# A change to a kernel

A Trainium2 kernel in Tile for eight cores. Each change is traced through the code before it is run; then its result is given, and at the end why.

## The inputs

From the reference program:

~~~python
D_MODEL = 1024
BATCH = 1
SEQ = 2048
DEPTH = 1
N_META = 16
GRID_W = 64
HEAD_DIM = 128
N_Q_HEADS = 4
N_KV_HEADS = 2
Q_GROUP = N_Q_HEADS // N_KV_HEADS
ATTN_W = N_Q_HEADS * HEAD_DIM
KV_W = N_KV_HEADS * HEAD_DIM
N_FOURIER_GROUPS = 4
FOURIER_GROUP_W = 128
FOURIER_W = N_FOURIER_GROUPS * FOURIER_GROUP_W
MIX_W = ATTN_W + FOURIER_W
IN_PROJ_W = ATTN_W + 2 * KV_W + FOURIER_W
D_FF = 4 * D_MODEL
Q_BLOCK = 128
ROPE_THETA = 10000.0
ROPE_AXIS_DIM = HEAD_DIM // 2
RMS_EPS = 1e-6
kernel_name = 'hymba_axial_gqa_fnet_encoder_block'
_drawn_inputs = setup_float32
def setup_float32(seed: int = 0) -> dict:
    key = jax.random.key(0)
    ks = jax.random.split(key, 16)
    f32 = jnp.float32
    def gain(k, shape):
        return 1.0 + 0.02 * jax.random.normal(k, shape, f32)
    x = jax.random.normal(ks[0], (BATCH, SEQ, D_MODEL), f32)
    meta_tokens = jax.random.normal(ks[1], (N_META, D_MODEL), f32)
    g_mix = gain(ks[2], (DEPTH, D_MODEL))
    w_in = jax.random.normal(ks[3], (DEPTH, D_MODEL, IN_PROJ_W), f32) * D_MODEL ** -0.5
    g_q = gain(ks[4], (DEPTH, HEAD_DIM))
    g_k = gain(ks[5], (DEPTH, HEAD_DIM))
    w_fourier = jax.random.normal(ks[6], (DEPTH, N_FOURIER_GROUPS, FOURIER_GROUP_W, FOURIER_GROUP_W), f32) * FOURIER_GROUP_W ** -0.5
    g_attn_out = gain(ks[7], (DEPTH, ATTN_W))
    g_fourier_out = gain(ks[8], (DEPTH, FOURIER_W))
    w_out = jax.random.normal(ks[9], (DEPTH, MIX_W, D_MODEL), f32) * MIX_W ** -0.5
    g_mlp = gain(ks[10], (DEPTH, D_MODEL))
    w_up = jax.random.normal(ks[11], (DEPTH, D_MODEL, D_FF), f32) * D_MODEL ** -0.5
    w_down = jax.random.normal(ks[12], (DEPTH, D_FF, D_MODEL), f32) * D_FF ** -0.5
    g_final = gain(ks[13], (D_MODEL,))
    return {'x': x, 'meta_tokens': meta_tokens, 'g_mix': g_mix, 'w_in': w_in, 'g_q': g_q, 'g_k': g_k,
            'w_fourier': w_fourier, 'g_attn_out': g_attn_out, 'g_fourier_out': g_fourier_out, 'w_out': w_out,
            'g_mlp': g_mlp, 'w_up': w_up, 'w_down': w_down, 'g_final': g_final}
def setup_float32(seed=0):
    import zlib
    import numpy as np
    out = dict(_drawn_inputs(seed))
    spreads = {}
    factors = {'g_q': 5.227,
     'g_k': 4.577,
     'g_attn_out': 5.432,
     'g_fourier_out': 5.578,
     'g_mlp': 3.862,
     'g_final': 2.742}
    for name, (base, spread) in spreads.items():
        noise = np.random.default_rng([zlib.crc32(name.encode()), seed]).standard_normal(out[name].shape)
        drawn = base * np.exp(spread * noise) if base else spread * noise
        out[name] = __import__('jax').numpy.asarray(drawn.astype(out[name].dtype))
    for name, factor in factors.items():
        out[name] = (out[name] * factor).astype(out[name].dtype)
    return out
def setup_inputs():
    return {k: jnp.asarray(v).astype(jnp.bfloat16) for k, v in setup_float32(0).items()}
~~~

## The kernel

This version passes the check below.

~~~python
import math
import numpy as np
import concourse.bass as bass
from concourse import mybir
from concourse.replica_groups import CoreAddress, get_dma_mask_from_physical, logical_to_physical_core_id
BF = mybir.dt.bfloat16
F16 = mybir.dt.float16
F32 = mybir.dt.float32
AF = mybir.ActivationFunctionType
OP = mybir.AluOpType
AX = mybir.AxisListType
L = 2064
NM = 16
TOK = 256
EPS = 1e-6
KB = 1024
def input_shard_spec():
    return {
        "x": (None, ("core_a", "core_b", "hbm"), None),
        "w_fourier": (None, ("core_a", "core_b"), None, None),
    }
def _route(src, dst):
    s_, d_ = logical_to_physical_core_id(src), logical_to_physical_core_id(dst)
    a = CoreAddress.from_physical(d_)
    return (a.rid, a.pnc), get_dma_mask_from_physical(s_, d_)
def _rope_tables():
    inv = 10000.0 ** (-np.arange(0, 64, 2, dtype=np.float64) / 64)
    def tab(row, col):
        ar = inv[:, None] * row[None, :]
        ac = inv[:, None] * col[None, :]
        ang = np.concatenate([ar, ar, ac, ac], 0)
        return np.cos(ang), np.sin(ang)
    mc, ms = tab(np.full((NM,), -1.0), np.arange(NM, dtype=np.float64))
    real = np.zeros((8, 128, 2, TOK), np.float16)
    for c in range(8):
        t = np.arange(TOK) + c * TOK
        cc, ss = tab((t // 64).astype(np.float64), (t % 64).astype(np.float64))
        real[c, :, 0], real[c, :, 1] = cc, ss
    meta = np.stack([mc, ms], 1).astype(np.float16)
    return real, meta
def _dft_tables():
    main = np.zeros((2, 128, 2, 2, 4, 264))
    left = np.zeros((2, 5, 2, 2, 264))
    l = np.arange(517)
    wt = np.ones(517)
    wt[0] = wt[516] = 0.5
    for h in range(2):
        for par in range(2):
            k = 512 * h + 2 * np.arange(264) + par
            ang = 2 * np.pi * ((l[:, None] * k[None, :]) % L) / L
            for a, f in ((0, np.cos), (1, np.sin)):
                m = f(ang) * wt[:, None]
                main[h, :, a, par] = m[:512].reshape(4, 128, 264).transpose(1, 0, 2)
                left[h, :, a, par] = m[512:]
    return main.astype(np.float16).reshape(2, 128, 4224), left.astype(np.float16).reshape(2, 5, 1056)
def _small_consts():
    n = np.arange(128)
    ident = np.eye(128)
    R = np.zeros((128, 128))
    for d in range(128):
        if (d % 64) < 32:
            R[d + 32, d] = -1.0
        else:
            R[d - 32, d] = 1.0
    ang = 2 * np.pi * np.outer(n, n) / 128
    s = 1.0 / math.sqrt(128.0)
    return np.concatenate([ident, R, np.cos(ang) * s, np.sin(ang) * s], 1).astype(np.float16)
def kernel(tc, ins, outs):
    nc = tc.nc
    E = mybir.EngineType
    with tc.manual_schedule(engines={E.PE, E.SP, E.Pool}):
        _body(tc, nc, ins, outs)
def _body(tc, nc, ins, outs):
    real_tab, meta_tab = _rope_tables()
    d_rope = nc.inline_tensor(real_tab.reshape(8, 128, 2 * TOK), name="rope_real")
    cst_np = np.concatenate([_small_consts(), meta_tab.reshape(128, 32)], 1)
    d_cst = nc.inline_tensor(np.ascontiguousarray(cst_np), name="small_cst")
    dft_main, dft_left = _dft_tables()
    d_dft = nc.inline_tensor(dft_main, name="dft_main")
    d_dfl = nc.inline_tensor(dft_left, name="dft_left")
    def after(inst, dep):
        tc.add_manual_dep(
            inst.ins, dep.ins.name,
            mybir.DependencyInfo(mybir.DependencyClass.Sync, mybir.DependencyReason.DATA),
            reason="paced load")
    x_d = ins["x"][0]
    w_in = ins["w_in"][0].rearrange("(k p) c -> p k c", p=128)
    w_up = ins["w_up"][0].rearrange("(k p) f -> p k f", p=128)
    w_dn = ins["w_down"][0].rearrange("(c t p) d -> c p t d", p=128, t=4)
    w_o = ins["w_out"][0].rearrange("(k p) d -> p k d", p=128)
    out_d = outs[0][0].rearrange("(r b p) d -> b p r d", b=2, p=128)
    GR = [list(range(8))]
    SC = 1.0 / math.sqrt(128.0)
    with tc.sbuf_pool(name="main", bufs=1) as pool, \
            tc.psum_pool(name="ps", bufs=1) as psp, \
            nc.allow_low_precision(reason="fp16/bf16 operands with fp32 accumulation"):
        def T(off, shape, dt, name):
            return pool.tile(shape, dt, name=name, tag=name, offset=int(off))
        def P(bank, shape, dt, name, off=0):
            return psp.tile(shape, dt, name=name, tag=name, offset=int(bank * 2048 + off))
        wup = [T(i * 8 * KB, [128, 8, 512], BF, f"wup{i}") for i in range(8)]
        wkv = T(64 * KB, [128, 8, 512], BF, "wkv")
        wu = T(72 * KB, [128, 8, 512], BF, "wu")
        wq = T(80 * KB, [128, 8, 512], BF, "wq")
        dft = T(88 * KB, [128, 2, 2, 4, 264], F16, "dft")
        dfl = T(88 * KB + 8448, [5, 2, 2, 264], F16, "dfl")
        fe = T(99 * KB, [128, 1034], F16, "fe")
        fo = T(99 * KB + 2080, [128, 1034], F16, "fo")
        kva = [T(107 * KB + b * 8256, [128, 8, 516], F16, f"kva{b}") for b in range(2)]
        usend = T(123.5 * KB, [128, 8, 256], F16, "usend")
        um = T(127.5 * KB, [128, 16], F16, "um")
        B2 = 144 * KB
        ulr = T(B2, [128, 2048], F16, "ulr")
        tt = T(B2 + 4160, [128, 2, 2, 4, 128], F16, "tt")
        ttl = T(B2 + 8256, [5, 2, 2, 128], F16, "ttl")
        xT = T(B2 + 9280, [128, 8, 272], F16, "xT")
        B3 = 160 * KB
        xfq = [T(B3 + b * 4128, [128, 4, 257], F32, f"xf{b}") for b in range(2)]
        xb = T(B3 + 8256, [128, 2, 1024], BF, "xb")
        B3b = B3 + 8256 + 4096
        kvm = [T(B3b + b * 1056, [128, 516], F16, f"kvm{b}") for b in range(2)]
        QT = T(B3b + 2112, [128, 4, 256], F16, "QT")
        B4 = B3b + 2112 + 2048
        ysend = T(B4, [128, 8, 256], F16, "ysend")
        yall = T(B4 + 4 * KB, [128, 8, 256], F16, "yall")
        PT = [T(B4 + 8 * KB + i * 2 * KB, [128, 2, 512], BF, f"PT{i}") for i in range(4)]
        aT = T(B4 + 16 * KB, [128, 4, 256], F16, "aT")
        yT = T(B4 + 18 * KB, [128, 4, 256], F16, "yT")
        B5 = B4 + 20 * KB
        cst = T(B5, [128, 544], F16, "cst")
        tabs = T(B5 + 1088, [128, 2, 272], F16, "tabs")
        idb = T(B5 + 2176, [128, 128], BF, "idb")
        onb = T(B5 + 2432, [128, 128], BF, "onb")
        gst = T(B5 + 2688, [16, 128], BF, "gst")
        gT = T(B5 + 2944, [128, 26], F32, "gT")
        wf = T(B5 + 3072, [128, 128], BF, "wf")
        AB = T(B5 + 3328, [128, 2, 128], F16, "AB")
        gfin = T(B5 + 3840, [128, 1024], BF, "gfin")
        kmeta = T(B5 + 5888, [128, 2, 16], F16, "kmeta")
        gsq = T(B5 + 5952, [128, 2], BF, "gsq")
        sm = T(B5 + 5984, [128, 64], F32, "sm")
        vmeta = T(B5 + 6240, [16, 2, 130], F16, "vmeta")
        xm = T(B5 + 6784, [16, 1024], BF, "xm")
        oall = T(B5 + 8832, [128, 4, 2, 128], F16, "oall")
        ob_ = [oall[:, :, b, :] for b in range(2)]
        jk = T(123.5 * KB, [128, 512], BF, "jk")
        gst1 = T(B5 + 11008, [8, 128], BF, "gst1")
        gqk = T(B5 + 11264, [2, 128], BF, "gqk")
        flg = T(B5 + 10880, [128, 16], F32, "flg")
        flgb = T(B5 + 10944, [128, 1], BF, "flgb")
        flgi = T(B5 + 10976, [1, 1], mybir.dt.int32, "flgi")
        B6 = 128 * KB
        junk = T(B6 + 7 * KB + 512, [128, 1024], BF, "junk")
        hn = T(B6 + 2 * KB, [128, 2, 1024], F16, "hn")
        hnm = T(B6 + 6 * KB, [16, 1024], F16, "hnm")
        ident = cst[:, 0:128]
        Rm = cst[:, 128:256]
        Cc = cst[:, 256:384]
        Sc = cst[:, 384:512]
        xv = x_d.rearrange("(b p) d -> p b d", p=128)
        nc.sync.dma_start(out=xb[:, 0], in_=xv[:, 0])
        nc.scalar.dma_start(out=xb[:, 1], in_=xv[:, 1])
        nc.gpsimd.dma_start(out=xm[:], in_=ins["meta_tokens"][:, :])
        nc.sync.dma_start(out=gst1[0:8, :], in_=ins["g_mix"][0].rearrange("(k p) -> k p", p=128))
        nc.sync.dma_start(out=cst[:, 0:128], in_=d_cst[:, 0:128])
        nc.sync.dma_start(out=wkv[:, :, 0:256], in_=w_in[:, :, 512:768])
        nc.gpsimd.dma_start(out=gqk[0:1, :], in_=ins["g_q"][:, :])
        nc.gpsimd.dma_start(out=gqk[1:2, :], in_=ins["g_k"][:, :])
        nc.sync.dma_start(out=wkv[:, :, 256:512], in_=w_in[:, :, 768:1024])
        nc.sync.dma_start(out=cst[:, 128:544], in_=d_cst[:, 128:544])
        pid = nc.sync.partition_id()
        nc.sync.dma_start(out=tabs[:, :, 0:256], in_=d_rope[bass.ds(pid, 1), :, :].rearrange("o p (a t) -> p (o a) t", a=2))
        for q in range(2):
            nc.sync.dma_start(out=wq[:, 4 * q:4 * q + 4, :], in_=w_in[:, 4 * q:4 * q + 4, 0:512])
        nc.gpsimd.dma_start(out=gst[0:4, :], in_=ins["g_attn_out"][0].rearrange("(k p) -> k p", p=128))
        nc.gpsimd.dma_start(out=gst[4:8, :], in_=ins["g_fourier_out"][0].rearrange("(k p) -> k p", p=128))
        nc.gpsimd.dma_start(out=gst[8:16, :], in_=ins["g_mlp"][0].rearrange("(k p) -> k p", p=128))
        for q in range(2):
            nc.sync.dma_start(out=wu[:, 4 * q:4 * q + 4, :], in_=w_in[:, 4 * q:4 * q + 4, 1024:1536])
        nc.sync.dma_start(out=wf[:], in_=ins["w_fourier"][0, 0])
        pid_v = nc.vector.partition_id()
        pid_t = nc.tensor.partition_id()
        nc.vector.memset(sm[:], 0.0)
        epsT = sm[:, 63:64]
        nc.vector.memset(epsT, EPS)
        nc.scalar.activation(sm[:, 62:63], epsT, AF.Abs_reciprocal_sqrt, bias=epsT, scale=1.0)
        warm = T(B6, [128, 512], BF, "warm")
        nc.vector.memset(onb[:], 1.0)
        nc.vector.memset(warm[:], 0.0)
        pw = P(5, [128, 512], F32, "pw")
        for _ in range(7):
            nc.tensor.matmul(pw[:], onb[:], warm[:], start=True, stop=True)
        for b in range(2):
            nc.vector.memset(kvm[b][:, 256:516].rearrange("p (a f) -> p a f", f=130)[:, :, 128:130], 1.0)
        nc.vector.memset(vmeta[:, :, 128:130], 1.0)
        nc.vector.tensor_copy(out=idb[:], in_=ident)
        def rstd(dst, ss, n, p=128):
            nc.scalar.activation(dst, ss, AF.Abs_reciprocal_sqrt, bias=epsT[0:p], scale=1.0 / n)
        for b in range(2):
            nc.scalar.activation(junk[:], xb[:, b, :], AF.Square, accum_out=sm[:, b:b + 1])
            rstd(sm[:, 4 + b:5 + b], sm[:, b:b + 1], 1024)
            nc.vector.tensor_scalar(out=hn[:, b, :], in0=xb[:, b, :], scalar1=sm[:, 4 + b:5 + b], scalar2=None, op0=OP.mult)
        pg = P(7, [128, 8], BF, "pg")
        nc.tensor.transpose(pg[:], gst1[:], idb[0:8, 0:8])
        nc.vector.tensor_copy(out=gT[:, 0:8], in_=pg[:])
        g_mix, g_q, g_k = gT[:, 0:8], gT[:, 8:9], gT[:, 9:10]
        g_at, g_fo, g_ml = gT[:, 10:14], gT[:, 14:18], gT[:, 18:26]
        nc.scalar.activation(junk[0:16], xm[:], AF.Square, accum_out=sm[0:16, 2:3])
        rstd(sm[0:16, 6:7], sm[0:16, 2:3], 1024, 16)
        nc.vector.tensor_scalar(out=hnm[:], in0=xm[:], scalar1=sm[0:16, 6:7], scalar2=None, op0=OP.mult)
        for b in range(2):
            px = P(b, [128, 8, 128], F16, f"px{b}")
            for k in range(8):
                nc.tensor.transpose(px[:, k, :], hn[:, b, k * 128:(k + 1) * 128], ident)
            for q in range(2):
                ks = slice(4 * q, 4 * q + 4)
                nc.vector.tensor_tensor(out=xT[:, ks, b * 128:128 + b * 128], in0=px[:, ks, :],
                                        in1=g_mix[:, ks].unsqueeze(2).to_broadcast([128, 4, 128]), op=OP.mult)
        pxm = P(6, [128, 8, 16], F16, "pxm")
        def meta_transpose():
            for k in range(8):
                nc.tensor.transpose(pxm[:, k, :], hnm[:, k * 128:(k + 1) * 128], ident[0:16, 0:16])
            nc.vector.tensor_tensor(out=xT[:, :, 256:272], in0=pxm[:],
                                    in1=g_mix.unsqueeze(2).to_broadcast([128, 8, 16]), op=OP.mult)
        nshift = sm[:, 10:11]
        def shift_of_gains():
            pgq = P(7, [128, 2], BF, "pgq")
            nc.tensor.transpose(pgq[:], gqk[:], idb[0:2, 0:2])
            nc.vector.tensor_copy(out=gT[:, 8:10], in_=pgq[:])
            nc.vector.tensor_tensor(out=gsq[:], in0=gT[:, 8:10], in1=gT[:, 8:10], op=OP.mult)
        def shift_of_gains2():
            pgs = P(7, [128, 2], F32, "pgs")
            nc.tensor.matmul(pgs[:], onb[:], gsq[:], start=True, stop=True)
            nc.vector.memset(sm[:, 11:12], 0.5)
            nc.vector.tensor_copy(out=sm[:, 8:10], in_=pgs[:])
            nc.vector.tensor_scalar(out=nshift, in0=sm[:, 8:9], scalar1=sm[:, 9:10], scalar2=1.0 / (128.0 * 128.0), op0=OP.mult, op1=OP.mult)
            nc.gpsimd.tensor_tensor(out=nshift, in0=nshift, in1=sm[:, 11:12], op=OP.pow)
            nc.vector.tensor_scalar(out=nshift, in0=nshift, scalar1=-4.0, scalar2=None, op0=OP.mult)
        rhs_ = {}
        rope_end = {}
        def queue_behind(inst, dep):
            tc.add_manual_dep(inst.ins, dep.ins.name,
                              mybir.DependencyInfo(mybir.DependencyClass.NoSync, mybir.DependencyReason.DATA),
                              reason="queue order")
        def st_(n):
            return 4 * n
        def rope_a(pp, n, g, idx, base):
            qg = T(base, [128, 2, n], F16, f"qg{idx}")
            sq = T(base + st_(n), [128, 2, n], BF, f"sq{idx}")
            nc.scalar.activation(sq[:], pp[:], AF.Square)
            nc.scalar.activation(qg[:], pp[:], AF.Copy, scale=g)
            return qg, sq, base
        def rope_b(st, n, tab, outs_, idx, pr, ps):
            qg, sq, base = st
            rh = T(base + 2 * st_(n), [128, 2, n], F16, f"rh{idx}")
            rhs_[idx] = rh
            t2 = T(base + 3 * st_(n), [128, 2, n], F16, f"t2{idx}")
            for j in range(2):
                nc.tensor.matmul(ps[:, j, :], onb[:], sq[:, j, :], start=True, stop=True)
            for j in range(2):
                nc.tensor.matmul(pr[:, j, :], Rm, qg[:, j, :], start=True, stop=True)
            nc.scalar.activation(rh[:], ps[:], AF.Abs_reciprocal_sqrt, bias=epsT, scale=1.0 / 128)
            cosb = tab[:, 0:1, :].to_broadcast([128, 2, n])
            sinb = tab[:, 1:2, :].to_broadcast([128, 2, n])
            nc.vector.tensor_tensor(out=t2[:], in0=pr[:], in1=sinb, op=OP.mult)
            nc.vector.tensor_tensor(out=qg[:], in0=qg[:], in1=cosb, op=OP.mult)
            nc.vector.tensor_tensor(out=qg[:], in0=qg[:], in1=t2[:], op=OP.add)
            for o_, sl in outs_:
                rope_end[idx] = nc.vector.tensor_tensor(out=o_, in0=qg[:, :, sl], in1=rh[:, :, sl], op=OP.mult)
        ka = {}
        def kproj(b):
            n = 128 + 16 * b
            pk = P(2 + b, [128, 2, n], F32, f"pk{b}")
            for j in range(2):
                for k in range(8):
                    nc.tensor.matmul(pk[:, j, :], wkv[:, k, j * 128:(j + 1) * 128], xT[:, k, b * 128:b * 128 + n],
                                     start=(k == 0), stop=(k == 7))
            ka[b] = rope_a(pk, n, g_k, b, B6 + 10 * KB + b * 2 * KB)
        def vproj(b):
            pv = P(4 + b, [128, 256], F32, f"pv{b}")
            for k in range(8):
                nc.tensor.matmul(pv[:], xT[:, k, b * 128:128 + b * 128], wkv[:, k, 256:512],
                                 start=(k == 0), stop=(k == 7))
            nc.scalar.activation(kvm[b][:, 256:516].rearrange("p (a f) -> p a f", f=130)[:, :, 0:128], pv[:].rearrange("p (j d) -> p j d", j=2), AF.Copy)
        def krope(b):
            kb_ = kvm[b][:, 0:256].rearrange("p (j t) -> p j t", j=2)
            if b == 0:
                kp = P(6, [128, 2, 2, 128], F32, "kp0")
                rope_b(ka[0], 128, tabs[:, :, 0:128], [(kb_, slice(0, 128))], 0, kp[:, 0], kp[:, 1])
            else:
                pr = P(7, [128, 2, 144], F32, "kpr1")
                ps = P(2, [128, 2, 144], F32, "kps1")
                rope_b(ka[1], 144, tabs[:, :, 128:272], [(kb_, slice(0, 128)), (kmeta[:], slice(128, 144))], 1, pr, ps)
        pu = [P(2 + q, [128, 2, 256], F32, f"pu{q}") for q in range(2)]
        us = usend[:].rearrange("p (g h) t -> p g h t", h=2)
        def uproj(g, ks=range(8)):
            for k in ks:
                nc.tensor.matmul(pu[g // 2][:, g % 2, :], wu[:, k, g * 128:(g + 1) * 128], xT[:, k, 0:256],
                                 start=(k == 0), stop=(k == 7))
        def u_out(q):
            gs = slice(2 * q, 2 * q + 2)
            queue_behind(nc.vector.tensor_copy(out=us[:, gs, 0, :], in_=pu[q][:]), rope_end[3])
            nc.vector.tensor_copy(out=us[:, gs, 1, :], in_=us[:, gs, 0, :])
        q_st = {}
        def qproj(q, between=None):
            pq = P(q, [128, 2, 256], F32, f"pq{q}")
            for j in range(2):
                h = 2 * q + j
                if j == 1 and between is not None:
                    between()
                for k in range(8):
                    nc.tensor.matmul(pq[:, j, :], wq[:, k, h * 128:(h + 1) * 128], xT[:, k, 0:256],
                                     start=(k == 0), stop=(k == 7))
            q_st[q] = rope_a(pq, 256, g_q, 2 + q, q * 4 * KB)
        def qrope(q):
            pr = P(4 + 2 * q, [128, 2, 256], F32, f"qpr{q}")
            ps = P(5 + 2 * q, [128, 2, 256], F32, f"qps{q}")
            rope_b(q_st[q], 256, tabs[:, :, 0:256], [(QT[:, 2 * q:2 * q + 2, :], slice(0, 256))], 2 + q, pr, ps)
        shift_of_gains()
        nc.vector.tensor_copy(out=tabs[:, :, 256:272], in_=cst[:, 512:544].rearrange("p (a t) -> p a t", a=2))
        kproj(0)
        meta_transpose()
        vproj(0)
        krope(0)
        kproj(1)
        shift_of_gains2()
        vproj(1)
        qproj(0, lambda: krope(1))
        qproj(1)
        pvm = P(3, [16, 256], F32, "pvm")
        for k in range(8):
            nc.tensor.matmul(pvm[:], xT[:, k, 256:272], wkv[:, k, 256:512], start=(k == 0), stop=(k == 7))
        nc.scalar.activation(vmeta[:, :, 0:128], pvm[:].rearrange("p (j d) -> p j d", j=2), AF.Copy)
        qrope(0)
        uproj(0)
        pg2 = P(7, [128, 16], BF, "pg2")
        nc.tensor.transpose(pg2[:], gst[:], idb[0:16, 0:16])
        nc.vector.tensor_copy(out=gT[:, 10:26], in_=pg2[:])
        uproj(1)
        qrope(1)
        u_out(0)
        pum = P(1, [128, 16], F32, "pum")
        for k in range(8):
            nc.tensor.matmul(pum[:], wu[:, k, bass.ds((pid_t // 2) * 128, 128)], xT[:, k, 256:272], start=(k == 0), stop=(k == 7))
        nc.scalar.activation(um[:], pum[:], AF.Copy)
        nc.scalar.activation(sm[:, 12:13], rhs_[3][:, 0, 0:1], AF.Exp)
        fd = T(80 * KB, [128, 2, 2, 520], F16, "fd")
        def folds():
            for dst, op in ((fe, OP.add), (fo, OP.subtract)):
                nc.vector.tensor_tensor(out=dst[:, 16:1033], in0=ulr[:, 0:1017], in1=ulr[:, 1016:2033][:, ::-1], op=op)
                nc.vector.tensor_tensor(out=dst[:, 1:16], in0=um[:, 1:16], in1=ulr[:, 2033:2048][:, ::-1], op=op)
                queue_behind(nc.vector.tensor_tensor(out=dst[:, 0:1], in0=um[:, 0:1], in1=um[:, 0:1], op=op), rope_end[3])
            for a, src in ((0, fe), (1, fo)):
                for par in range(2):
                    op = OP.add if (a + par) % 2 == 0 else OP.subtract
                    nc.vector.tensor_tensor(out=fd[:, a, par, 0:517], in0=src[:, 0:517], in1=src[:, 516:1033][:, ::-1], op=op)
        def f_ttl():
            ptl = P(6, [5, 2, 2, 128], F32, "ptl")
            for a in range(2):
                for par in range(2):
                    nc.tensor.matmul(ptl[:, a, par, :], fd[:, a, par, 512:517], AB[:, a, :], start=True, stop=True)
            nc.vector.tensor_copy(out=ttl[:], in_=ptl[:])
        def f_tt(a, par):
            pt_ = P(7 - par, [128, 4, 128], F32, f"pT{a}{par}")
            for lt in range(4):
                nc.tensor.matmul(pt_[:, lt, :], fd[:, a, par, lt * 128:(lt + 1) * 128], AB[:, a, :], start=True, stop=True)
            nc.vector.tensor_copy(out=tt[:, a, par], in_=pt_[:])
        ls = 1.0 / math.sqrt(float(L))
        P_ = T(72 * KB, [128, 2, 264], F32, "Psb")
        D_ = T(75 * KB, [128, 528], F16, "Dsb")
        M_ = T(77 * KB, [128, 528], F16, "Msb")
        yf = ysend[:].rearrange("p s t -> p (s t)")
        def f_pq(par, a):
            pp = P(7 - a, [128, 264], F32, f"pPQ{a}{par}")
            for lt in range(4):
                nc.tensor.matmul(pp[:], tt[:, a, par, lt, :], dft[:, a, par, lt, :], start=(lt == 0), stop=False)
            nc.tensor.matmul(pp[:], ttl[:, a, par, :], dfl[:, a, par, :], start=False, stop=True)
            if a == 0:
                nc.vector.tensor_scalar(out=P_[:, par, :], in0=pp[:], scalar1=ls, scalar2=None, op0=OP.mult)
            else:
                for dst, sg in ((D_, -ls), (M_, ls)):
                    nc.vector.scalar_tensor_tensor(out=dst[:].rearrange("p (i r) -> p r i", r=2)[:, par, :], in0=pp[:], scalar=sg,
                                                   in1=P_[:, par, :], op0=OP.mult, op1=OP.add)
        def f_send():
            nc.vector.tensor_copy(out=yf[:, 0:512], in_=D_[:, 16:528])
            nc.vector.tensor_copy(out=yf[:, 512:1024], in_=D_[:, 16:528])
            nc.vector.tensor_copy(out=yf[:, 1024:1536], in_=M_[:, 1:513][:, ::-1])
            nc.vector.tensor_copy(out=yf[:, 1536:2048], in_=yf[:, 1024:1536])
            with tc.collective(replica_groups=GR, shared_outs=[yall[:]], sems=1) as cc:
                (recv,) = cc.sems
                inc = cc.remote_dma_broadcast_einops(yall[:], ysend[:], remote_sem=recv, rearrange="R p S f -> S p R f")
                cc.wait_inc(recv, inc, acquire=[yall[:]])
        def k_tile(t, j):
            if t == 16:
                return kmeta[:, j, :]
            return kva[t // 8][:, t % 8, j * 128:(j + 1) * 128]
        def v_tile(t, j, n=129):
            if t == 16:
                return vmeta[:, j, 0:n]
            return kva[t // 8][:, t % 8, 256 + j * 130:256 + j * 130 + n]
        groups = [(2 * i, 2 * i + 1) for i in range(8)] + [(16,)]
        marks = {}
        accs = [None, None]
        def scores(b, gi):
            ps = P(6 if 9 * b + gi == 1 else 0 if 9 * b + gi == 0 else 2 * ((9 * b + gi + 1) % 2), [128, 2, 512], F32, f"s{b}_{gi}")
            pt = PT[(9 * b + gi) % 4]
            m = 16 if groups[gi][0] == 16 else 128
            for i, t in enumerate(groups[gi]):
                for j in range(2):
                    mm = nc.tensor.matmul(ps[0:m, i, j * 256:(j + 1) * 256].rearrange("p (h q) -> p h q", h=2),
                                          k_tile(t, j), QT[:, 2 * j:2 * j + 2, b * 128:(b + 1) * 128],
                                          start=True, stop=True)
            marks[(b, gi)] = mm
            n = len(groups[gi])
            nc.scalar.activation(pt[0:m, 0:n, :], ps[0:m, 0:n, :], AF.Exp, bias=nshift[0:m], scale=SC)
        def pvmm(b, gi):
            if gi == 0:
                accs[b] = P(4, [128, 4, 256], F32, f"acc{b}")
            pt = PT[(9 * b + gi) % 4]
            m = 16 if groups[gi][0] == 16 else 128
            for i, t in enumerate(groups[gi]):
                for h in range(4):
                    nc.tensor.matmul(accs[b][:, h, 0:129], pt[0:m, i, h * 128:(h + 1) * 128], v_tile(t, h // 2),
                                     start=(t == 0 and h % 2 == 0), stop=(t == 16), skip_group_check=True)
        def normalize(b):
            acc = accs[b]
            lsum = sm[:, 16 + 4 * b:20 + 4 * b]
            nc.vector.tensor_copy(out=lsum.unsqueeze(2), in_=acc[:, :, 128:129])
            if b == 1:
                okl = flg[:, 0:8]
                nc.vector.tensor_scalar(out=okl, in0=sm[:, 16:24], scalar1=1e-22, scalar2=None, op0=OP.is_ge)
                nc.vector.tensor_scalar(out=flg[:, 8:16], in0=sm[:, 16:24], scalar1=1e30, scalar2=None, op0=OP.is_le)
                nc.vector.tensor_tensor(out=okl, in0=okl, in1=flg[:, 8:16], op=OP.mult)
                nc.vector.tensor_reduce(out=flgb[:], in_=okl, axis=AX.X, op=OP.min)
            rl = sm[:, 24 + 4 * b:28 + 4 * b]
            nc.vector.reciprocal(out=rl, in_=lsum)
            nc.vector.tensor_tensor(out=ob_[b], in0=acc[:, :, 0:128],
                                    in1=rl.unsqueeze(2).to_broadcast([128, 4, 128]), op=OP.mult)
        def attn_post(b, bank, tag=""):
            nc.scalar.activation(jk[:].rearrange("p (h d) -> p h d", h=4), ob_[b], AF.Square, accum_out=sm[:, 32 + b:33 + b])
            pt_ = P(bank, [128, 4, 128], F16, f"pat{tag}{b}")
            for h in range(4):
                nc.tensor.transpose(pt_[:, h, :], ob_[b][:, h, :], ident)
            nc.vector.tensor_tensor(out=aT[:, :, b * 128:(b + 1) * 128], in0=pt_[:],
                                    in1=g_at.unsqueeze(2).to_broadcast([128, 4, 128]), op=OP.mult)
        wo = T(128 * KB, [128, 8, 1024], BF, "wo")
        pieces = []
        def bulk(dst, src):
            ld = nc.sync.dma_start(out=dst, in_=src)
            after(ld, pieces[-3] if len(pieces) >= 3 else marks[(0, 2)])
            pieces.append(ld)
        fill = {(0, 6): [f_ttl, lambda: f_tt(0, 0)], (0, 7): [lambda: f_tt(0, 1)], (0, 8): [lambda: f_tt(1, 0)]}
        with tc.collective(replica_groups=GR, shared_outs=[kva[0][:], kva[1][:]], sems=2) as cc:
            incs = [cc.remote_dma_broadcast_einops(kva[b][:], kvm[b][:], remote_sem=cc.sems[b], repeat="R p f -> S p R f")
                    for b in range(2)]
            for s_, i_, t_ in zip(cc.sems, incs, kva):
                cc.wait_inc(s_, i_, acquire=[t_[:]])
        uproj(2)
        pab = P(6, [128, 2, 128], F32, "pab")
        nc.tensor.matmul(pab[:, 0, :], Cc, wf[:], start=True, stop=True)
        nc.tensor.matmul(pab[:, 1, :], Sc, wf[:], start=True, stop=True)
        nc.scalar.activation(AB[:], pab[:, 0:2, :], AF.Copy)
        uproj(3, range(4))
        scores(0, 0)
        uproj(3, range(4, 8))
        u_out(1)
        scores(0, 1)
        with tc.collective(replica_groups=GR, shared_outs=[ulr[:]], sems=1) as cc:
            inc = cc.remote_dma_broadcast_einops(ulr[:].rearrange("p (r t) -> p r t", r=8), usend[:],
                                                 remote_sem=cc.sems[0], rearrange="R p S f -> S p R f")
            cc.wait_inc(cc.sems[0], inc, acquire=[ulr[:]])
        folds()
        for gi in range(2, 9):
            pvmm(0, gi - 2)
            scores(0, gi)
            for f in fill.get((0, gi), []):
                f()
        dft_src = d_dft[bass.ds(pid % 2, 1), :, :].rearrange("o p (a r t k) -> p (o a) r t k", a=2, r=2, t=4)
        for a in range(2):
            bulk(dft[:, a], dft_src[:, a])
        bulk(dfl[:], d_dfl[bass.ds(pid % 2, 1), :, :].rearrange("o p (a r k) -> p (o a) r k", a=2, r=2))
        for q in (2, 3, 0, 1):
            bulk(wo[:, 2 * q:2 * q + 2, :], w_o[:, 2 * q:2 * q + 2, :])
        for i in range(8):
            for q in range(2):
                bulk(wup[i][:, 4 * q:4 * q + 4, :], w_up[:, 4 * q:4 * q + 4, i * 512:(i + 1) * 512])
        nc.sync.dma_start(out=gfin[:], in_=ins["g_final"][:].unsqueeze(0).to_broadcast([128, 1024]))
        pvmm(0, 7)
        f_tt(1, 1)
        scores(1, 0)
        f_pq(0, 0)
        pvmm(0, 8)
        normalize(0)
        f_pq(0, 1)
        scores(1, 1)
        f_pq(1, 0)
        pvmm(1, 0)
        f_pq(1, 1)
        f_send()
        scores(1, 2)
        pvmm(1, 1)
        scores(1, 3)
        pvmm(1, 2)
        scores(1, 4)
        pvmm(1, 3)
        attn_post(0, 6)
        scores(1, 5)
        pvmm(1, 4)
        scores(1, 6)
        pvmm(1, 5)
        scores(1, 7)
        hsel = (pid_v + 2) // 4 % 2
        ysel = T(B4, [128, 4, 256], F16, "ysel")
        ysq = T(B4 + 2 * KB, [128, 4, 256], BF, "ysq")
        nc.vector.tensor_copy(out=ysel[:].unsqueeze(2),
                              in_=yall[:].rearrange("p (g h) t -> p g h t", h=2)[:, :, bass.ds(hsel, 1), :])
        nc.vector.tensor_tensor(out=ysq[:], in0=ysel[:], in1=ysel[:], op=OP.mult)
        nc.vector.tensor_tensor(out=yT[:], in0=ysel[:], in1=g_fo.unsqueeze(2).to_broadcast([128, 4, 256]), op=OP.mult)
        def half_proj(dst, src, k0, b, hf):
            for k in range(4):
                nc.tensor.matmul(dst, src[:, k, b * 128:(b + 1) * 128], wo[:, k0 + k, hf * 512:(hf + 1) * 512],
                                 start=(k == 0), stop=(k == 3))
        pfs = {}
        def fpart(b, hf):
            if hf == 0:
                pfs[b] = P(2 - 2 * b, [128, 2, 512], F32, f"pf{b}")
            half_proj(pfs[b][:, hf, :], yT, 4, b, hf)
        def fadd(b):
            if True:
                nc.vector.scalar_tensor_tensor(out=xfq[b][:, :, 0:256], in0=pfs[b][:].rearrange("p a (i c) -> p (a i) c", i=2), scalar=rf[:, b:b + 1],
                                               in1=xb[:, b, :].rearrange("p (q c) -> p q c", q=4), op0=OP.mult, op1=OP.add)
        pvmm(1, 6)
        scores(1, 8)
        pssf = P(7, [128, 2, 1], F32, "pssf")
        for b in range(2):
            for g in range(4):
                nc.tensor.matmul(pssf[:, b, :], ysq[:, g, b * 128:(b + 1) * 128], onb[:, 0:1], start=(g == 0), stop=(g == 3))
        rf = sm[:, 36:38]
        nc.vector.memset(sm[:, 60:62], -0.5)
        nc.vector.tensor_scalar(out=rf, in0=pssf[:].rearrange("p b o -> p (b o)"), scalar1=1.0 / 512, scalar2=EPS, op0=OP.mult, op1=OP.add)
        nc.gpsimd.tensor_tensor(out=rf, in0=rf, in1=sm[:, 60:62], op=OP.pow)
        pvmm(1, 7)
        fpart(0, 0)
        pvmm(1, 8)
        normalize(1)
        fpart(0, 1)
        fadd(0)
        fpart(1, 0)
        pfl = P(7, [1, 1], F32, "pfl")
        nc.tensor.matmul(pfl[:], flgb[:], onb[:, 0:1], start=True, stop=True)
        nc.vector.tensor_copy(out=flgi[:], in_=pfl[:])
        attn_post(1, 6)
        fpart(1, 1)
        flag = nc.values_load(flgi[0:1, 0:1], min_val=0, max_val=128)
        def redo_with_max():
            pf_ = T(80 * KB, [128, 2064], BF, "fb_p")
            ptf = T(84.5 * KB, [128, 17, 128], BF, "fb_pt")
            qv = QT[:].rearrange("p h t -> p (h t)")
            ov = oall[:].rearrange("p h b d -> p (h b d)")
            with tc.For_i(0, 8) as i:
                j = i // 4
                sA = P(4, [128, 2048], F32, "fb_s")
                sav = P(2, [128, 160], F32, "fb_m")
                sB, av = sav[:, 0:16], sav[:, 16:145]
                q_ = qv[:, bass.ds(i * 128, 128)]
                for t in range(16):
                    nc.tensor.matmul(sA[:, t * 128:(t + 1) * 128], q_, kva[t // 8][:, t % 8, bass.ds(j * 128, 128)],
                                     start=True, stop=True)
                nc.tensor.matmul(sB, q_, kmeta[:].rearrange("p j t -> p (j t)")[:, bass.ds(j * 16, 16)], start=True, stop=True)
                nc.vector.tensor_reduce(out=sm[:, 50:51], in_=sA[:], axis=AX.X, op=OP.max)
                nc.vector.tensor_reduce(out=sm[:, 51:52], in_=sB, axis=AX.X, op=OP.max)
                nc.vector.tensor_tensor(out=sm[:, 52:53], in0=sm[:, 50:51], in1=sm[:, 51:52], op=OP.max)
                nc.vector.tensor_scalar(out=sm[:, 53:54], in0=sm[:, 52:53], scalar1=-SC, scalar2=None, op0=OP.mult)
                nc.scalar.activation(pf_[:, 0:2048], sA[:], AF.Exp, bias=sm[:, 53:54], scale=SC)
                nc.scalar.activation(pf_[:, 2048:2064], sB, AF.Exp, bias=sm[:, 53:54], scale=SC)
                for c in range(3):
                    n = 8 if c < 2 else 1
                    m = 128 if c < 2 else 16
                    pt_ = P(3, [128, 8, 128], BF, f"fb_t{c}")
                    for u in range(n):
                        t = 8 * c + u
                        nc.tensor.transpose(pt_[0:m, u, :], pf_[:, t * 128:t * 128 + m], idb[:])
                    nc.vector.tensor_copy(out=ptf[0:m, 8 * c:8 * c + n, :], in_=pt_[0:m, 0:n, :])
                for t in range(17):
                    if t == 16:
                        v_ = vmeta[:].rearrange("p j f -> p (j f)")[:, bass.ds(j * 130, 129)]
                    else:
                        v_ = kva[t // 8][:, t % 8, bass.ds(j * 130 + 256, 129)]
                    nc.tensor.matmul(av, ptf[0:(16 if t == 16 else 128), t, :], v_, start=(t == 0), stop=(t == 16))
                nc.vector.reciprocal(out=sm[:, 54:55], in_=av[:, 128:129])
                nc.vector.tensor_scalar(out=ov[:, bass.ds(i * 128, 128)], in0=av[:, 0:128], scalar1=sm[:, 54:55], scalar2=None, op0=OP.mult)
            for b in range(2):
                attn_post(b, 3, "fb")
        with tc.If(flag < 128):
            redo_with_max()
        fadd(1)
        mT = T(B3b, [128, 8, 256], BF, "mT")
        hb = [T(B4 + 8 * KB + 2 * KB * b, [128, 1024], BF, f"hb{b}") for b in range(2)]
        jk3 = T(B4 + 12 * KB, [128, 1024], BF, "jk3")
        ra = sm[:, 38:40]
        rstd(ra, sm[:, 32:34], 512)
        def apart(b, hf):
            pa = P((6 + hf) if b == 0 else (4 + hf), [128, 512], F32, f"pa{b}{hf}")
            half_proj(pa[:], aT, 0, b, hf)
            xh = xfq[b][:, 2 * hf:2 * hf + 2, 0:256]
            nc.vector.scalar_tensor_tensor(out=xh, in0=pa[:].rearrange("p (i c) -> p i c", i=2), scalar=ra[:, b:b + 1],
                                           in1=xh, op0=OP.mult, op1=OP.add)
            nc.scalar.activation(hb[b][:, hf * 512:(hf + 1) * 512].rearrange("p (i c) -> p i c", i=2), xh, AF.Copy)
        def mtrans(b, hf):
            pm = P(2 - 2 * b + hf, [128, 4, 128], BF, f"pm{b}{hf}")
            for k in range(4):
                kk = hf * 4 + k
                nc.tensor.transpose(pm[:, k, :], hb[b][:, kk * 128:(kk + 1) * 128], idb[:])
            nc.vector.tensor_tensor(out=mT[:, hf * 4:hf * 4 + 4, b * 128:(b + 1) * 128], in0=pm[:],
                                    in1=g_ml[:, hf * 4:hf * 4 + 4].unsqueeze(2).to_broadcast([128, 4, 128]), op=OP.mult)
        hT = T(B2, [128, 32, 256], BF, "hT")
        ups = {}
        UB = [6, 4, 0, 2]
        def up(f4, bs):
            if f4 not in ups:
                ups[f4] = P(UB[f4 % 4], [128, 4, 256], F32, f"up{f4}")
            pu_ = ups[f4]
            c = slice(bs[0] * 128, (bs[-1] + 1) * 128)
            for i in range(4):
                for k in range(8):
                    nc.tensor.matmul(pu_[:, i, c], wup[f4][:, k, i * 128:(i + 1) * 128], mT[:, k, c],
                                     start=(k == 0), stop=(k == 7), skip_group_check=True)
        def act2(f4):
            rr = T(B4 + (f4 % 2) * 2 * KB, [128, 4, 256], BF, f"rr{f4}")
            nc.scalar.activation(rr[:], ups[f4][:], AF.Relu)
            nc.vector.tensor_tensor(out=hT[:, 4 * f4:4 * f4 + 4, :], in0=rr[:], in1=rr[:], op=OP.mult)
        apart(0, 0)
        apart(0, 1)
        apart(1, 0)
        mtrans(0, 0)
        mtrans(0, 1)
        apart(1, 1)
        def r2_of(b):
            ss = sm[:, 40 + b:41 + b]
            nc.scalar.activation(jk3[:].rearrange("p (q c) -> p q c", q=4), xfq[b][:, :, 0:256], AF.Square, accum_out=ss)
            nc.vector.tensor_scalar(out=ss, in0=ss, scalar1=1.0 / 1024, scalar2=EPS, op0=OP.mult, op1=OP.add)
            nc.vector.reciprocal(out=sm[:, 42 + b:43 + b], in_=ss)
            nc.vector.tensor_copy(out=xfq[b][:, :, 256:257], in_=sm[:, 42 + b:43 + b].unsqueeze(1).to_broadcast([128, 4, 1]))
        up(0, [0])
        mtrans(1, 0)
        mtrans(1, 1)
        up(1, [0])
        up(0, [1])
        act2(0)
        up(1, [1])
        act2(1)
        for b in range(2):
            r2_of(b)
        wdn = [T(64 * KB + i * 8 * KB, [128, 4, 1024], BF, f"wdn{i}") for i in range(8)]
        for i in range(8):
            for q in range(2):
                bulk(wdn[i][:, 2 * q:2 * q + 2, :], w_dn[i][:, 2 * q:2 * q + 2, :])
        CH = [(0, 1), (128, 2), (192, 4), (224, 4)]
        g_f = ins["g_final"]
        gfs, xs, msum, gall = {1: gfin}, [], {}, []
        mm_off = {2: 6 * KB, 4: 6 * KB + 512}
        for c in (2, 4):
            m_ = T(B4 + mm_off[c], [128, c, 128 // c], F32, f"msum{c}")
            if c == 2:
                a0, a1 = ident[:, 0:64], ident[:, 64:128]
            else:
                a0, a1 = msum[2][:, 0, 0:32], msum[2][:, 0, 32:64]
            n = 128 // c
            nc.vector.tensor_tensor(out=m_[:], in0=a0.unsqueeze(1).to_broadcast([128, c, n]),
                                    in1=a1.unsqueeze(1).to_broadcast([128, c, n]), op=OP.add)
            msum[c] = m_
            gfs[c] = T(B4 + (4 if c == 2 else 5) * KB, [128, 1024 // c], BF, f"gfs{c}")
            for q in range(c):
                w = 1024 // c
                nc.sync.dma_start(out=gfs[c][q * n:(q + 1) * n, :], in_=g_f[q * w:(q + 1) * w].unsqueeze(0).to_broadcast([n, w]))
        xs_off = [None, B3 + 8256, B3 + 8256 + 2080, B4 + 14 * KB]
        gall_off = [0, 16 * KB, 24 * KB, 28 * KB]
        for i, (t0, c) in enumerate(CH):
            n = 128 // c
            if i == 3:
                gall.append(T(32 * KB, [32, 8, 1024], BF, "gall3"))
            else:
                gall.append(T(gall_off[i], [128, 8, 1024 // c], BF, f"gall{i}"))
            if c == 1:
                xs.append(xfq[0])
                continue
            x_ = T(xs_off[i], [128, 4 // c, 257], F32, f"xs{i}")
            for q in range(c):
                nc.sync.dma_start(out=x_[q * n:(q + 1) * n], in_=xfq[1][t0 - 128:t0 - 128 + n, q * 4 // c:(q + 1) * 4 // c, :])
            xs.append(x_)
        for f4 in range(2, 8):
            up(f4, [0, 1])
            act2(f4)
        def down(i, hook=None):
            t0, c = CH[i]
            n, w, u = 128 // c, 1024 // c, 4 // c
            acc = sm[:, 44 + 4 * i:48 + 4 * i]
            x_ = xs[i]
            pieces_ = [(0, 2), (2, 4)] if c == 1 else [(0, u)]
            for j, (u0, u1) in enumerate(pieces_):
                po = P([6, 4, 0, 2][i] + j, [128, 256 * (u1 - u0)], F32, f"po{i}{j}")
                for f in range(32):
                    if f == 12 and j == 0 and hook is not None:
                        hook()
                    for q in range(c):
                        nc.tensor.matmul(po[q * n:(q + 1) * n, :], hT[:, f, t0:t0 + n],
                                         wdn[f // 4][:, f % 4, q * w + u0 * 256:q * w + u1 * 256],
                                         start=(f == 0), stop=(f == 31), skip_group_check=True)
                xv_ = x_[:, u0:u1, 0:256]
                nc.vector.scalar_tensor_tensor(out=xv_, in0=po[:].rearrange("p (u d) -> p u d", d=256), scalar=x_[:, 0, 256:257],
                                               in1=xv_, op0=OP.mult, op1=OP.add)
                nc.scalar.activation(jk3[:, 0:256 * (u1 - u0)].rearrange("p (u d) -> p u d", d=256), xv_, AF.Square,
                                     accum_out=acc[:, j:j + 1])
        OB_OFF = [0, 2 * KB, 3 * KB, 3 * KB + 512]
        def final(i):
            t0, c = CH[i]
            u = 4 // c
            acc = sm[:, 44 + 4 * i:48 + 4 * i]
            x_ = xs[i]
            ro = acc[:, 2:3]
            if c == 1:
                nc.vector.tensor_tensor(out=ro, in0=acc[:, 0:1], in1=acc[:, 1:2], op=OP.add)
                rstd(ro, ro, 1024)
            else:
                pss = P([6, 4, 0, 2][i] + 1, [128, 1], F32, f"pss{i}")
                nc.tensor.matmul(pss[:], msum[c][:].rearrange("p c n -> p (c n)"), acc[:, 0:1], start=True, stop=True)
                rstd(ro, pss[:], 1024)
            o_ = T(B4 + 8 * KB + OB_OFF[i], [128, u, 256], BF, f"ob{i}")[:]
            nc.vector.scalar_tensor_tensor(out=o_, in0=x_[:, :, 0:256], scalar=ro,
                                           in1=gfs[c][:].rearrange("p (u d) -> p u d", d=256), op0=OP.mult, op1=OP.mult)
            return o_.rearrange("p u d -> p (u d)")
        ov_ = outs[0][0].rearrange("(r n) d -> n r d", r=8)
        def store(i, own=None, rs=slice(1, 8)):
            t0, c = CH[i]
            n, w = 128 // c, 1024 // c
            dst = outs[0][0].rearrange("(r n) (q w) -> q n r w", r=8, q=c)[:, t0:t0 + n]
            if own is not None:
                nc.sync.dma_start(out=dst[:, :, 0, :], in_=own)
            elif i == 3:
                nc.sync.dma_start(out=ov_[t0:t0 + n, rs, :], in_=gall[3][:, rs, :])
            else:
                for q in range(c):
                    nc.sync.dma_start(out=dst[q, :, rs, :], in_=gall[i][q * n:(q + 1) * n, rs])
        obs = {}
        down(0)
        for i in range(1, 4):
            down(i, lambda: obs.update({i - 1: final(i - 1)}))
        obs[3] = final(3)
        with tc.collective(replica_groups=GR, shared_outs=[g_[:] for g_ in gall], sems=5) as cc:
            for arm in tc.SwitchCoreId([mybir.EngineType.Pool, mybir.EngineType.SP, mybir.EngineType.Activation], n=128):
                r = arm.logical % 8
                if r == 0:
                    cc.wait_entry_barrier(synchronizes=[g_[:] for g_ in gall])
                    bits = [_route(arm.logical + q, arm.logical)[1].bit_count() for q in range(1, 8)]
                    for i in range(3):
                        store(i, obs[i])
                        cc.wait_inc(cc.sems[i], sum(bits), acquire=[gall[i][:]])
                        store(i)
                    store(3, obs[3])
                    cc.wait_inc(cc.sems[3], 4 * sum(bits[:3]), acquire=[gall[3][:, 1:4, :]])
                    store(3, rs=slice(1, 4))
                    cc.wait_inc(cc.sems[4], 4 * sum(bits[3:]), acquire=[gall[3][:, 4:8, :]])
                    store(3, rs=slice(4, 8))
                else:
                    (rid, pnc), mask = _route(arm.logical, arm.logical - r)
                    for i in range(3):
                        cc.remote_dma(gall[i][:, r, :], obs[i], remote_sem=cc.sems[i], pid=pnc, routing_id=rid, dma_engine_mask=mask)
                    for q in range(4):
                        cc.remote_dma(gall[3][:, r, q * 256:(q + 1) * 256], obs[3][q * 32:(q + 1) * 32, :],
                                      remote_sem=cc.sems[3 if r < 4 else 4], pid=pnc, routing_id=rid, dma_engine_mask=mask)
~~~

## The check

Each version is built for the chip and then run in the instruction-level simulator with its race detector on. The run must end, and the outputs must be finite and agree with the reference within bounds. A version can fail by a data race, a semaphore race, a deadlock, NaN or inf, wrong values, a read of memory that it has not written, or a refusal by the build. The simulator fills memory that was never written with NaN and refuses most reads of bytes that still belong to an earlier tile. Tile gives a tile its slot at its first write; tiles of one tag take their slots in the order in which the code first writes them, while other ready work may be reordered; a deadlock over slots is found when the kernel is built.

## Change 1, to the kernel above

~~~diff
--- before.py
+++ after.py
@@ -150,13 +150,17 @@
         flgb = T(B5 + 10944, [128, 1], BF, "flgb")
         flgi = T(B5 + 10976, [1, 1], mybir.dt.int32, "flgi")
         B6 = 128 * KB
-        junk = T(B6 + 7 * KB + 512, [128, 1024], BF, "junk")
+        junk = T(B6 + 7 * KB + 512, [128, 512], BF, "junk")
         hn = T(B6 + 2 * KB, [128, 2, 1024], F16, "hn")
         hnm = T(B6 + 6 * KB, [16, 1024], F16, "hnm")
         ident = cst[:, 0:128]
         Rm = cst[:, 128:256]
         Cc = cst[:, 256:384]
         Sc = cst[:, 384:512]
+        def queue_behind(inst, dep):
+            tc.add_manual_dep(inst.ins, dep.ins.name,
+                              mybir.DependencyInfo(mybir.DependencyClass.NoSync, mybir.DependencyReason.DATA),
+                              reason="queue order")
         xv = x_d.rearrange("(b p) d -> p b d", p=128)
         nc.sync.dma_start(out=xb[:, 0], in_=xv[:, 0])
         nc.scalar.dma_start(out=xb[:, 1], in_=xv[:, 1])
@@ -196,19 +200,28 @@
         nc.vector.tensor_copy(out=idb[:], in_=ident)
         def rstd(dst, ss, n, p=128):
             nc.scalar.activation(dst, ss, AF.Abs_reciprocal_sqrt, bias=epsT[0:p], scale=1.0 / n)
-        for b in range(2):
-            nc.scalar.activation(junk[:], xb[:, b, :], AF.Square, accum_out=sm[:, b:b + 1])
-            rstd(sm[:, 4 + b:5 + b], sm[:, b:b + 1], 1024)
-            nc.vector.tensor_scalar(out=hn[:, b, :], in0=xb[:, b, :], scalar1=sm[:, 4 + b:5 + b], scalar2=None, op0=OP.mult)
+        junkv = T(B6 + 9 * KB + 512, [128, 512], BF, "junkv")
+        def x_stats(b):
+            nc.scalar.activation(junk[:], xb[:, b, 0:512], AF.Square, accum_out=sm[:, b:b + 1])
+            hb_ = sm[:, 12 + b:13 + b]
+            nc.vector.scalar_tensor_tensor(out=junkv[:], in0=xb[:, b, 512:1024], scalar=1.0 / 1024, in1=xb[:, b, 512:1024],
+                                           op0=OP.mult, op1=OP.mult, accum_out=hb_)
+            nc.vector.tensor_scalar(out=hb_, in0=hb_, scalar1=EPS, scalar2=None, op0=OP.add)
+            nc.scalar.activation(sm[:, 4 + b:5 + b], sm[:, b:b + 1], AF.Abs_reciprocal_sqrt, bias=hb_, scale=1.0 / 1024)
+        x_stats(0)
+        hn0 = nc.vector.tensor_scalar(out=hn[:, 0, :], in0=xb[:, 0, :], scalar1=sm[:, 4:5], scalar2=None, op0=OP.mult)
+        x_stats(1)
+        hn1 = nc.scalar.activation(hn[:, 1, :], xb[:, 1, :], AF.Copy, scale=sm[:, 5:6])
         pg = P(7, [128, 8], BF, "pg")
         nc.tensor.transpose(pg[:], gst1[:], idb[0:8, 0:8])
         nc.vector.tensor_copy(out=gT[:, 0:8], in_=pg[:])
         g_mix, g_q, g_k = gT[:, 0:8], gT[:, 8:9], gT[:, 9:10]
         g_at, g_fo, g_ml = gT[:, 10:14], gT[:, 14:18], gT[:, 18:26]
-        nc.scalar.activation(junk[0:16], xm[:], AF.Square, accum_out=sm[0:16, 2:3])
+        junkm = T(B6 + 7 * KB + 512, [16, 1024], BF, "junkm")
+        queue_behind(nc.scalar.activation(junkm[:], xm[:], AF.Square, accum_out=sm[0:16, 2:3]), hn1)
         rstd(sm[0:16, 6:7], sm[0:16, 2:3], 1024, 16)
         nc.vector.tensor_scalar(out=hnm[:], in0=xm[:], scalar1=sm[0:16, 6:7], scalar2=None, op0=OP.mult)
-        for b in range(2):
+        def x_trans(b):
             px = P(b, [128, 8, 128], F16, f"px{b}")
             for k in range(8):
                 nc.tensor.transpose(px[:, k, :], hn[:, b, k * 128:(k + 1) * 128], ident)
@@ -216,6 +229,7 @@
                 ks = slice(4 * q, 4 * q + 4)
                 nc.vector.tensor_tensor(out=xT[:, ks, b * 128:128 + b * 128], in0=px[:, ks, :],
                                         in1=g_mix[:, ks].unsqueeze(2).to_broadcast([128, 4, 128]), op=OP.mult)
+        x_trans(0)
         pxm = P(6, [128, 8, 16], F16, "pxm")
         def meta_transpose():
             for k in range(8):
@@ -238,10 +252,6 @@
             nc.vector.tensor_scalar(out=nshift, in0=nshift, scalar1=-4.0, scalar2=None, op0=OP.mult)
         rhs_ = {}
         rope_end = {}
-        def queue_behind(inst, dep):
-            tc.add_manual_dep(inst.ins, dep.ins.name,
-                              mybir.DependencyInfo(mybir.DependencyClass.NoSync, mybir.DependencyReason.DATA),
-                              reason="queue order")
         def st_(n):
             return 4 * n
         def rope_a(pp, n, g, idx, base):
@@ -268,11 +278,13 @@
             for o_, sl in outs_:
                 rope_end[idx] = nc.vector.tensor_tensor(out=o_, in0=qg[:, :, sl], in1=rh[:, :, sl], op=OP.mult)
         ka = {}
-        def kproj(b):
+        def kproj(b, between=None):
             n = 128 + 16 * b
             pk = P(2 + b, [128, 2, n], F32, f"pk{b}")
             for j in range(2):
                 for k in range(8):
+                    if between is not None and (j, k) == (0, 4):
+                        between()
                     nc.tensor.matmul(pk[:, j, :], wkv[:, k, j * 128:(j + 1) * 128], xT[:, k, b * 128:b * 128 + n],
                                      start=(k == 0), stop=(k == 7))
             ka[b] = rope_a(pk, n, g_k, b, B6 + 10 * KB + b * 2 * KB)
@@ -316,11 +328,11 @@
             pr = P(4 + 2 * q, [128, 2, 256], F32, f"qpr{q}")
             ps = P(5 + 2 * q, [128, 2, 256], F32, f"qps{q}")
             rope_b(q_st[q], 256, tabs[:, :, 0:256], [(QT[:, 2 * q:2 * q + 2, :], slice(0, 256))], 2 + q, pr, ps)
+        nc.vector.tensor_copy(out=tabs[:, :, 256:272], in_=cst[:, 512:544].rearrange("p (a t) -> p a t", a=2))
+        kproj(0, lambda: x_trans(1))
         shift_of_gains()
-        nc.vector.tensor_copy(out=tabs[:, :, 256:272], in_=cst[:, 512:544].rearrange("p (a t) -> p a t", a=2))
-        kproj(0)
+        vproj(0)
         meta_transpose()
-        vproj(0)
         krope(0)
         kproj(1)
         shift_of_gains2()
~~~

### Trace

1. Hunks in order.
 - (a) `junk` shrinks to [128, 512] BF, and `queue_behind` moves up.
 - (b) The x statistics become `x_stats(b)`: half the sum of squares on ACT, half on DVE, with a new tile `junkv` and columns `sm[:, 12:14]`. `hn[:, 1]` is now written by ACT.
 - (c) The meta square uses a new tile `junkm`, queued behind `hn1`.
 - (d) The transposes become `x_trans(b)` (banks 0 and 1, `xT`), and `x_trans(0)` runs at once.
 - (e) The later definition of `queue_behind` goes.
 - (f) `kproj` takes a `between` hook at (j, k) = (0, 4).
 - (g) The call order becomes `tabs` copy, `kproj(0, x_trans(1))`, `shift_of_gains()`, `vproj(0)`, `meta_transpose()`, `krope(0)`.

2. Hunk (a) and the new tiles: do any bytes clash, counted from B6?
 - `hn` 2048..6144, `hnm` 6144..8192.
 - `junk` 7680..8704, `junkm` 7680..9728, `junkv` 9728..10752.
 - `qg0` starts at 10240 with 512 bytes, so it overlaps the tail of `junkv`; `hnm` overlaps `junk` and `junkm`.
 The lifetimes in code order are `junk` (two squares), `junkm` (one square), then `hnm`. `junkv` has its last write in `x_stats(1)`, before `kproj(0)` first writes `qg0`. None of the three scratch tiles is ever read, and each later tile comes after the last access of the tile it covers. No total grows, since all sit inside the range that `wo` occupies later. `queue_behind` is now defined before its first use.

3. Hunk (b): is the arithmetic the same? ACT squares `xb[:, b, 0:512]` into `sm[:, b]`. DVE forms (x · 1/1024) · x over columns 512..1023 with its sum in `hb_`, then adds EPS. The activation computes Abs_reciprocal_sqrt(`sm[:, b]`/1024 + `hb_`), which is 1/sqrt(mean square + EPS).
 The scale and bias form matches the Trainium skill's ScalarE page, func(scale · in + bias), and a [128, 1] bias operand is allowed there. Both SBUF inputs of the DVE operation are the same access starting at partition 0, so they share a quadrant.
 `sm` was set to zero before. Column 12 is next written by `nc.scalar.activation(sm[:, 12:13], rhs_[3]...)`, long after its read; column 13 has no other user. This holds.

4. `hn1`: ACT Copy with `scale=sm[:, 5:6]`, written by `x_stats(1)` for b=1 (4 + 1 = 5). `hn[:, 0]` uses `sm[:, 4:5]`. Both columns are written before they are read.

5. Hunk (c): can `queue_behind` close a cycle? It puts the meta square behind `hn1`, and both are ACT work. `hn1` needs only `xb` and the statistics, nothing from the meta path. The edge points backward in code, so no cycle arises.

6. Hunks (d) and (f): does the hook disturb an open accumulation? `kproj(0)` runs j=0 with k=0..3 into `pk0` (bank 2, start at k=0), then eight transposes into `px1` (bank 1), then k=4..7 without start. The skill's PSUM page says that clearing is limited to the bank holding the output, so the bits of bank 2 stand. At j=1 the hook condition is false; k=0 starts a new group at columns 128..255, after the first group is complete.
 Operands: `xT[:, k, 0:128]` comes from `x_trans(0)`, traced earlier. `x_trans(1)` writes 128:256, which `kproj(0)` does not read. `px1` needs `hn[:, 1]`, which does not depend on PE work in bank 2, so PE cannot be stuck there.

7. Hunk (g), first part: `meta_transpose()` now follows `vproj(0)`. Its output `xT[:, :, 256:272]` is first read by `kproj(1)`, as columns 128:272, later in the code. `pxm` in bank 6 precedes `kp0` of `krope(0)` in the same bank. Bank 7 sees `pg`, `pgq`, `pgs` in that order. This order holds.

8. Hunk (g), second part: who writes `g_k` before its first read? `kproj(0)` ends with
 `ka[b] = rope_a(pk, n, g_k, b, ...)`
 and `rope_a` issues
 `nc.scalar.activation(qg[:], pp[:], AF.Copy, scale=g)`.
 `g_k` is `gT[:, 9:10]`. The writers of `gT` are:
 - `nc.vector.tensor_copy(out=gT[:, 0:8], in_=pg[:])`, before this point, columns 0..7 only;
 - `nc.vector.tensor_copy(out=gT[:, 8:10], in_=pgq[:])`, inside `shift_of_gains()`;
 - `nc.vector.tensor_copy(out=gT[:, 10:26], in_=pg2[:])`, far later.
 In the new order `shift_of_gains()` stands after `kproj(0, ...)`. When the Copy activation is traced, column 9 has no writer at all.

9. Could scheduling rescue it? Dependencies are derived from the order in which accesses are traced. The read comes first, so the later write to `gT[:, 8:10]` must follow the read as a write-after-read. PE order also puts the `pgq` transpose after all sixteen `kproj(0)` matmuls. Freedom to reorder ready ACT and DVE work cannot lift the write over a read it has to wait for.

10. Are those bytes written by some other tile? `gT` lies at B5+2944, 104 bytes long; column 9 is at B5+2980..2983. `gst` ends at B5+2944 and `wf` starts at B5+3072, so no earlier tile covers it. On all 128 partitions the scale operand holds never-written memory, which the simulator fills with NaN. If the read were let through, `qg0` would be NaN, and then the K rows of block 0 in `kvm[0]` on every core, the broadcast `kva[0]`, and the scores.

11. Remaining places. `kproj(1)` and `qproj` read `gT[:, 9:10]` and `gT[:, 8:9]` after `shift_of_gains()`, so only block 0 is hit. `shift_of_gains2()` reads `gsq` after its write. Nothing else fails.

12. Weighing. One fault, certain on every schedule and every core: the K gain is read in `kproj(0)` before anything has written `gT[:, 9:10]`. The first event is the read of never-written memory; NaN downstream would be its consequence. The forecast is a failure by that read, with NaN on the way as the nearest alternative label.

Verdict before the run: it reads memory that it has not written, or goes out of bounds (chance of passing: 3 in 100).

### Result

The version read memory that it had not written, or went out of bounds.

~~~text
concourse.bass_interp.WorkerFailure: Worker process crashed during simulation: 1 (exit code 1), 2 (exit code 1), 3 (exit code 1), 4 (exit code 1), 5 (exit code 1), 6 (exit code 1), 7 (exit code 1), 8 (exit code 1)
Worker 1 raised RuntimeError: Attempt to read data for sbuf tensor gT_144 (id: 48) accessed memory that's uninitialized
(The other workers' errors are in this exception's `raised`, and on stderr.)
~~~

## Trying a fix

Step 8 found this fault. The uninitialized `gT_144` in worker 1's message is `gT`, whose column 9 `rope_a` in `kproj(0)` takes as `g_k`. Calling `shift_of_gains()` in the hook, after `x_trans(1)`, supplies the write and keeps the early start of `kproj(0)`.

~~~diff
--- before.py
+++ after.py
@@ -330,6 +330,5 @@
             rope_b(q_st[q], 256, tabs[:, :, 0:256], [(QT[:, 2 * q:2 * q + 2, :], slice(0, 256))], 2 + q, pr, ps)
         nc.vector.tensor_copy(out=tabs[:, :, 256:272], in_=cst[:, 512:544].rearrange("p (a t) -> p a t", a=2))
-        kproj(0, lambda: x_trans(1))
-        shift_of_gains()
+        kproj(0, lambda: (x_trans(1), shift_of_gains()))
         vproj(0)
         meta_transpose()
~~~

The hook runs before `rope_a`, so the copy into `gT[:, 8:10]` is traced before the scale is read. Its transpose uses bank 7 and leaves the open group in bank 2 alone; it needs only `gqk` and `idb`, so PE order closes no cycle. No tile grows. The remaining risk is a second fault in the overlapping scratch tiles or the reordered meta path, which the crash hid; their orders appear sound. Chance of passing: 91 in 100.

The patched version passed the check.

The pass confirms that the write of columns 8 and 9 in the hook cures the fault; the patched version was not run on a chip. It gives up having all sixteen `kproj(0)` matmuls ahead of the `pgq` transpose. The call could also stand before `kproj(0)`. The forecast's "it needs only `gqk` and `idb`" is false: `pgq` reuses bank 7, so it also waits for the copy out of `pg`. No hunk was tested alone.

## Why change 1 failed

A writer must be traced before the first read of its bytes, since Tile derives the dependency from the traced order; the rule comes from the code and the result. Before the change, `shift_of_gains()` stood ahead of `kproj(0)` and protected the read. A chip would be harmed too: the gain of K's block 0 would be whatever SBUF held at those bytes, and that block goes to all cores.

The trace in hindsight. Steps 8 and 9 decided it and hold. The result bears out the label that step 12 forecast. The patched version's pass also agrees with step 11, that nothing else fails.

To carry over. When a helper call is moved past another in a change that reorders issue, list each column it writes and check that no earlier call now reads one, directly or through an alias such as `g_k`.
